# Layer-1 weight hi/lo pairs built by casting and accumulating DMAs on the gpsimd queue, with a five-pair rotation and deeper prefetch

A Trainium2 kernel in Tile, reviewed for correctness before it was run.

## The reference

~~~python
import jax, jax.numpy as jnp
from jax import lax
import numpy as np
D_MODEL = 1024
BATCH = 1
SEQ = 512
DEPTH = 2
EXPAND = 2
D_INNER = EXPAND * D_MODEL
D_POOL = D_INNER // 2
D_SB = D_INNER - D_POOL
POOL_WINDOWS = (2, 4, 8, 16)
N_POOL_GROUPS = len(POOL_WINDOWS)
POOL_GROUP = D_POOL // N_POOL_GROUPS
SB_HEAD_DIM = 64
SB_HEADS = D_SB // SB_HEAD_DIM
SB_BLOCK = 128
CONV_WIDTH = 3
D_CONV = D_INNER
D_IN_EVEN = D_POOL + 3 * D_SB + D_INNER
D_IN_ODD = 3 * D_CONV + D_INNER
N_EVEN = (DEPTH + 1) // 2
N_ODD = DEPTH // 2
EPS = 1e-6
kernel_name = "hybrid_pool_stickbreak_shortconv_adaln"
def rmsnorm(x, g):
    xf = x.astype(jnp.float32)
    y = xf * lax.rsqrt(jnp.mean(xf * xf, axis=-1, keepdims=True) + EPS)
    return (y * g.astype(jnp.float32)).astype(x.dtype)
def adaln_params(c, w, b):
    m = jax.nn.silu(c) @ w + b
    shift, scale, gate = jnp.split(m, 3, axis=-1)
    return shift[:, None, :], scale[:, None, :], gate[:, None, :]
def pool_mixer(u, w_grp, scale):
    bsz, s, _ = u.shape
    uf = u.astype(jnp.float32)
    cs = jnp.cumsum(uf, axis=1)
    pos = jnp.arange(s, dtype=jnp.float32)
    outs = []
    for gi, w in enumerate(POOL_WINDOWS):
        sl = slice(gi * POOL_GROUP, (gi + 1) * POOL_GROUP)
        cg = cs[..., sl]
        prev = jnp.pad(cg, ((0, 0), (w, 0), (0, 0)))[:, :s]
        count = jnp.minimum(pos + 1.0, float(w))[None, :, None]
        outs.append((cg - prev) / count - uf[..., sl])
    p = jnp.stack(outs, axis=2).astype(u.dtype)
    y = jnp.einsum('bsgc,gcd->bsgd', p, w_grp).reshape(bsz, s, D_POOL)
    return y * scale
def stick_breaking_attention(q, k, v):
    bsz, s, _, _ = q.shape
    qh, kh, vh = (jnp.swapaxes(t, 1, 2) for t in (q, k, v))
    inv_sqrt = 1.0 / np.sqrt(SB_HEAD_DIM).astype(np.float32)
    outs = []
    for blk in range(s // SB_BLOCK):
        q0 = blk * SB_BLOCK
        end = q0 + SB_BLOCK
        qb = qh[:, :, q0:end]
        kb = kh[:, :, :end]
        vb = vh[:, :, :end]
        z = jnp.einsum('bhqd,bhkd->bhqk', qb, kb).astype(jnp.float32) * inv_sqrt
        q_pos = jnp.arange(q0, end)[:, None]
        k_pos = jnp.arange(end)[None, :]
        causal = k_pos < q_pos
        log_fail = jnp.where(causal, -jax.nn.softplus(z), 0.0)
        after = lax.cumsum(log_fail, axis=3, reverse=True) - log_fail
        a = jnp.where(causal, jnp.exp(jax.nn.log_sigmoid(z) + after), 0.0)
        outs.append(jnp.einsum('bhqk,bhkd->bhqd', a.astype(vb.dtype), vb))
    o = jnp.concatenate(outs, axis=2)
    return jnp.swapaxes(o, 1, 2).reshape(bsz, s, SB_HEADS * SB_HEAD_DIM)
def even_mixer(h, w_in, pool_w, pool_scale, w_out):
    bsz, s, _ = h.shape
    proj = h @ w_in
    u_pool, q, k, v, gate = jnp.split(
        proj, [D_POOL, D_POOL + D_SB, D_POOL + 2 * D_SB, D_POOL + 3 * D_SB], axis=-1)
    y_pool = pool_mixer(u_pool, pool_w, pool_scale)
    shp = (bsz, s, SB_HEADS, SB_HEAD_DIM)
    y_sb = stick_breaking_attention(q.reshape(shp), k.reshape(shp), v.reshape(shp))
    y = jnp.concatenate([y_pool, y_sb], axis=-1) * jax.nn.silu(gate)
    return y @ w_out
def odd_mixer(h, w_in, conv_w, conv_b, w_out):
    s = h.shape[1]
    proj = h @ w_in
    gb, gc, u, gate = jnp.split(proj, [D_CONV, 2 * D_CONV, 3 * D_CONV], axis=-1)
    u = gc * u
    up = jnp.pad(u, ((0, 0), (CONV_WIDTH - 1, 0), (0, 0)))
    conv = conv_b + sum(up[:, j:j + s] * conv_w[j] for j in range(CONV_WIDTH))
    y = gb * conv * jax.nn.silu(gate)
    return y @ w_out
def setup_inputs(seed: int = 0) -> dict:
    key = jax.random.key(seed)
    ks = jax.random.split(key, 16)
    f32 = jnp.float32
    D = D_MODEL
    nrm = lambda k, shp, sc: jax.random.normal(k, shp, f32) * sc
    return {
        "x": nrm(ks[0], (BATCH, SEQ, D), 1.0),
        "c": nrm(ks[1], (BATCH, D), 1.0),
        "norm_g": 1.0 + nrm(ks[2], (DEPTH, D), 0.02),
        "ada_w": nrm(ks[3], (DEPTH, D, 3 * D), 0.1 * D ** -0.5),
        "ada_b": nrm(ks[4], (DEPTH, 3 * D), 0.01),
        "even_w_in": nrm(ks[5], (N_EVEN, D, D_IN_EVEN), D ** -0.5),
        "pool_w": nrm(ks[6], (N_EVEN, N_POOL_GROUPS, POOL_GROUP, POOL_GROUP), POOL_GROUP ** -0.5),
        "pool_scale": 1.0 + nrm(ks[7], (N_EVEN, D_POOL), 0.02),
        "even_w_out": nrm(ks[8], (N_EVEN, D_INNER, D), D_INNER ** -0.5),
        "odd_w_in": nrm(ks[9], (N_ODD, D, D_IN_ODD), D ** -0.5),
        "conv_w": nrm(ks[10], (N_ODD, CONV_WIDTH, D_CONV), CONV_WIDTH ** -0.5),
        "conv_b": nrm(ks[11], (N_ODD, D_CONV), 0.01),
        "odd_w_out": nrm(ks[12], (N_ODD, D_INNER, D), D_INNER ** -0.5),
        "final_g": 1.0 + nrm(ks[13], (D,), 0.02),
    }
def reference(x, c, norm_g, ada_w, ada_b, even_w_in, pool_w, pool_scale, even_w_out,
              odd_w_in, conv_w, conv_b, odd_w_out, final_g):
    for i in range(DEPTH):
        shift, scale, gate = adaln_params(c, ada_w[i], ada_b[i])
        h = rmsnorm(x, norm_g[i]) * (1.0 + scale) + shift
        j = i // 2
        if i % 2 == 0:
            y = even_mixer(h, even_w_in[j], pool_w[j], pool_scale[j], even_w_out[j])
        else:
            y = odd_mixer(h, odd_w_in[j], conv_w[j], conv_b[j], odd_w_out[j])
        x = x + ((1.0 + gate) * y).astype(x.dtype)
    return rmsnorm(x, final_g)
_drawn_inputs = setup_inputs
def setup_inputs(seed=0):
    import zlib
    import numpy as np
    out = dict(_drawn_inputs(seed))
    spreads = {}
    factors = {'ada_b': 2.971, 'pool_scale': 19.607, 'conv_b': 25.831, 'final_g': 7.533}
    for name, (base, spread) in spreads.items():
        noise = np.random.default_rng([zlib.crc32(name.encode()), seed]).standard_normal(out[name].shape)
        drawn = base * np.exp(spread * noise) if base else spread * noise
        out[name] = __import__('jax').numpy.asarray(drawn.astype(out[name].dtype))
    for name, factor in factors.items():
        out[name] = (out[name] * factor).astype(out[name].dtype)
    return out
~~~

## The kernel before

This version passed the check below.

~~~python
from contextlib import ExitStack
import concourse.bass as bass
import concourse.tile as tile
from concourse import mybir
from concourse.masks import make_identity
F32 = mybir.dt.float32
F32R = mybir.dt.float32r
AF = mybir.ActivationFunctionType
ALU = mybir.AluOpType
PSUM = bass.MemoryType.PSUM
PE = mybir.EngineType.PE
ACT = mybir.EngineType.Activation
DVE = mybir.EngineType.DVE
POOL = mybir.EngineType.Pool
SP = mybir.EngineType.SP
P = 128
S = 512
D = 1024
KT = D // P
EPS = 1e-6
WINDOWS = (2, 4, 8, 16)
PAD = 16
C_G = 0
C_B = 16
C_PS = 64
C_CW = 72
C_CB = 120
C_FG = 136
C_INV = 144
N_CST = 160
class Trunk:
    def __init__(self, ctx, tc, io):
        self.tc, self.nc, self.io = tc, tc.nc, io
        pool = lambda name, bufs, **kw: ctx.enter_context(tc.tile_pool(name=name, bufs=bufs, **kw))
        self.c1 = pool("c1", 1)
        self.wp = pool("wp", 2)
        self.yp = pool("yp", 9)
        self.ap = pool("ap", 1)
        self.tp = pool("tp", 2)
        self.pm = pool("pm", 3, space=PSUM)
        self.pz = pool("pz", 5, space=PSUM)
        self.units = []
        self.loaded = 0
        self.split_done = 0
        self.used = 0
    def t512(self, tag, n=S, bufs=2):
        return self.tp.tile([P, n], F32, tag=tag, name=tag, bufs=bufs)
    def hilo(self, hi, lo, src, eng=None, ordered=False):
        a = self.nc.scalar.copy(out=hi, in_=src)
        b = (eng or self.nc.vector).tensor_tensor(out=lo, in0=src, in1=hi.bitcast(F32), op=ALU.subtract)
        if ordered:
            self.tc.keep_in_program_order(a)
            self.tc.keep_in_program_order(b)
    def add_unit(self, src, cols=1024, lo_eng=None):
        self.units.append(dict(src=src, cols=cols, lo_eng=lo_eng, dst=None))
        return len(self.units) - 1
    def load_upto(self, n):
        while self.loaded < min(n, len(self.units)):
            u = self.units[self.loaded]
            u["raw"] = self.wp.tile([P, 1024], F32, tag="raw", name="raw", bufs=3)
            self.nc.sync.dma_start(u["raw"][:, : u["cols"]], u["src"])
            self.loaded += 1
    def split_upto(self, n, ordered=False):
        while self.split_done < min(n, len(self.units)):
            self.load_upto(self.split_done + 1)
            u = self.units[self.split_done]
            c = u["cols"]
            if u["dst"] is None:
                hi = self.wp.tile([P, 1024], F32R, tag="whi", name="whi", bufs=3)
                lo = self.wp.tile([P, 1024], F32R, tag="wlo", name="wlo", bufs=3)
            else:
                hi, lo = u["dst"]
            self.hilo(hi[:, :c], lo[:, :c], u["raw"][:, :c], u["lo_eng"], ordered)
            u["w"] = (hi, lo)
            self.split_done += 1
    def next_unit(self, ahead=2):
        i = self.used
        self.split_upto(i + 1)
        self.load_upto(i + 3)
        self.split_upto(i + 1 + ahead)
        self.load_upto(i + 4)
        self.used += 1
        return self.units[i]["w"]
    def ada_load(self, layer, part, kt, early=None):
        if early is not None:
            raw = early[:, (2 * kt + part) % 4]
        else:
            raw = self.wp.tile([P, 1024], F32, tag="araw", name="araw", bufs=3)
        self.nc.sync.dma_start(raw, self.io["ada"][layer, part * KT + kt])
        return raw
    def ada_dot(self, layer, part, kt, raw, ordered=False):
        nc = self.nc
        col = self.adacol(layer, part, kt)
        b = C_B + layer * 24 + part * KT + kt
        ins = nc.vector.tensor_tensor_reduce(
            raw, raw, self.cbc, 1.0, self.cst[:, b : b + 1], ALU.mult, ALU.add, col
        )
        if ordered:
            self.tc.keep_in_program_order(ins)
        if part == 1:
            nc.vector.scalar_tensor_tensor(
                col, col, 1.0, self.cst[:, C_G + layer * 8 + kt : C_G + layer * 8 + kt + 1], ALU.add, ALU.mult
            )
        elif part == 2:
            nc.vector.tensor_scalar_add(col, col, 1.0)
    def ada_next(self, n):
        for _ in range(min(n, len(self.ada_rest))):
            a = self.ada_rest.pop(0)
            self.ada_dot(*a, self.ada_load(*a), True)
    def adacol(self, layer, part, kt):
        i = layer * 24 + part * KT + kt
        return self.ada[:, i : i + 1]
    def square(self, kt, sl, out=None):
        sq = self.t512("t") if out is None else out
        n = sl.stop - sl.start
        self.nc.scalar.activation(sq[:, :n], self.x[kt][:, sl], AF.Square)
        return sq
    def colsum(self, ps, t, first, last):
        self.nc.tensor.matmul(ps, self.ones, t, start=first, stop=last)
    def rstd(self, ps, rs, sl):
        nc = self.nc
        n = sl.stop - sl.start
        y = rs[:, sl]
        nc.scalar.activation(y, ps, AF.Abs_reciprocal_sqrt, bias=self.eps, scale=1.0 / D)
        v = self.t512("sgp")[:, :n]
        r = self.t512("sgp")[:, :n]
        nc.scalar.activation(r, y, AF.Square)
        if n == S:
            nc.scalar.activation(v, ps, AF.Identity, bias=self.heps, scale=-0.5 / D)
        else:
            nc.vector.tensor_scalar(v, ps, -0.5 / D, -0.5 * EPS, ALU.mult, ALU.add)
        nc.vector.tensor_tensor(out=r, in0=r, in1=v, op=ALU.mult)
        nc.vector.scalar_tensor_tensor(y, r, 1.5, y, ALU.add, ALU.mult)
        return y
    def warm(self, n):
        ps = self.zbank()
        for _ in range(n):
            self.nc.tensor.matmul(ps, self.zero[:, :P], self.zero, start=True, stop=True)
    def preload_rsqrt(self, after):
        n = after.shape[0]
        self.nc.scalar.activation(self.junk[:n], after, AF.Abs_reciprocal_sqrt, bias=self.eps[:n], scale=0.0)
    def h_scale(self, layer, kt, rstd, sl):
        t = self.t512("t")[:, : sl.stop - sl.start]
        self.nc.vector.scalar_tensor_tensor(
            t, self.x[kt][:, sl], self.adacol(layer, 1, kt), rstd, ALU.mult, ALU.mult
        )
        return t
    def h_hi(self, layer, kt, t, sl):
        self.nc.scalar.activation(self.hh[kt][:, sl], t, AF.Identity, bias=self.adacol(layer, 0, kt))
    def h_lo(self, layer, kt, t, sl):
        self.nc.vector.scalar_tensor_tensor(
            self.hl[kt][:, sl], t, self.adacol(layer, 0, kt), self.hh[kt][:, sl].bitcast(F32), ALU.add, ALU.subtract
        )
    def make_h(self, layer, kt, rstd, sl):
        t = self.h_scale(layer, kt, rstd, sl)
        self.h_hi(layer, kt, t, sl)
        self.h_lo(layer, kt, t, sl)
    def mm3(self, ps, wh, wl, xh, xl, first, last):
        mm = self.nc.tensor.matmul
        mm(ps, wh, xh, start=first, stop=False)
        mm(ps, wh, xl, start=False, stop=False)
        mm(ps, wl, xh, start=False, stop=last)
    def mtile(self):
        wh, wl = self.next_unit()
        ps = self.pm.tile([P, S], F32, tag="m", name="m")
        for k in range(KT):
            c = slice(k * P, (k + 1) * P)
            self.mm3(ps, wh[:, c], wl[:, c], self.hh[k], self.hl[k], k == 0, k == KT - 1)
        return ps
    def ytile(self):
        return (
            self.yp.tile([P, S], F32R, tag="yh", name="yh"),
            self.yp.tile([P, S], F32R, tag="yl", name="yl"),
        )
    def silu_ps(self, ps, tag):
        sg = self.t512(tag)
        self.nc.scalar.activation(sg, ps, AF.Sigmoid)
        self.nc.vector.tensor_tensor(out=sg, in0=sg, in1=ps, op=ALU.mult)
        return sg
    def out_mm(self, ps, w, ys, ks, sl=slice(0, S), n=8):
        wh, wl = w
        for k in ks:
            c = slice(k * P, (k + 1) * P)
            yh, yl = ys[k]
            self.mm3(ps[:, sl], wh[:, c], wl[:, c], yh[:, sl], yl[:, sl], k == 0, k == n - 1)
    def x_add(self, layer, mt, ps, sl=slice(0, S)):
        x = self.x[mt][:, sl]
        self.nc.vector.scalar_tensor_tensor(x, ps[:, sl], self.adacol(layer, 2, mt), x, ALU.mult, ALU.add)
    def mbank(self):
        return self.pm.tile([P, S], F32, tag="m", name="m")
    def zbank(self):
        return self.pz.tile([P, S], F32, tag="z", name="zb")
    def outproj(self, layer, ys, hook=None):
        for mt in range(8):
            w = self.next_unit()
            ps = self.mbank()
            self.out_mm(ps, w, ys, range(8))
            self.x_add(layer, mt, ps)
            if hook:
                hook(mt)
    def outproj_norm(self, layer, ys, late=None):
        acc = []
        full, ha, hb = slice(0, S), slice(0, 256), slice(256, S)
        def post(mt, ps):
            self.x_add(layer, mt, ps)
            if mt == 0:
                acc.append(self.square(mt, full, self.t512("yt", bufs=1)))
            else:
                sq = self.square(mt, full)
                self.nc.vector.tensor_tensor(out=acc[0], in0=acc[0], in1=sq, op=ALU.add)
        first = 0
        if late:
            w0, w1 = self.next_unit(), self.next_unit(1)
            p0, p1 = self.mbank(), self.mbank()
            early = (0, 1, 4, 5, 6)
            self.out_mm(p0, w0, ys, early)
            late()
            self.out_mm(p1, w1, ys, early)
            for ks in ((2, 3), (7,)):
                self.out_mm(p0, w0, ys, ks)
                self.out_mm(p1, w1, ys, ks)
            post(0, p0)
            post(1, p1)
            first = 2
        for mt in range(first, 6):
            w = self.next_unit()
            ps = self.mbank()
            self.out_mm(ps, w, ys, range(8))
            post(mt, ps)
        w6, w7 = self.next_unit(), self.next_unit(4)
        p6, p7 = self.mbank(), self.mbank()
        rs = self.t512("u", S + PAD, 1)
        acc = acc[0]
        def post6(sl):
            self.x_add(layer, 6, p6, sl)
            sq = self.square(6, sl, self.t512("u0", S + PAD, 1))[:, :256]
            self.nc.vector.tensor_tensor(out=acc[:, sl], in0=acc[:, sl], in1=sq, op=ALU.add)
        def post7(sl):
            self.x_add(layer, 7, p7, sl)
            return self.square(7, sl, self.t512("u1", S + PAD, 1))[:, :256]
        def stats(sl, sq):
            ps = self.zbank()[:, :256]
            self.colsum(ps, acc[:, sl], True, False)
            self.colsum(ps, sq, False, True)
            return self.rstd(ps, rs, sl)
        self.out_mm(p6, w6, ys, range(8), ha)
        post6(ha)
        self.out_mm(p7, w7, ys, range(8), ha)
        sq = post7(ha)
        self.out_mm(p6, w6, ys, range(5), hb)
        ra = stats(ha, sq)
        self.out_mm(p6, w6, ys, range(5, 8), hb)
        post6(hb)
        self.out_mm(p7, w7, ys, range(8), hb)
        sq = post7(hb)
        return ra, lambda: stats(hb, sq)
    def qk_post(self, ps, which):
        nc = self.nc
        lo_half, hi_half = slice(0, 64), slice(64, 128)
        ap = self.ap
        if which == "q":
            qe = ap.tile([P, S], F32R, tag="qe", name="qe")
            qo = ap.tile([P, S], F32R, tag="qo", name="qo")
            nc.scalar.copy(out=qe[lo_half], in_=ps[lo_half])
            nc.scalar.copy(out=qo[hi_half], in_=ps[hi_half])
            nc.vector.tensor_tensor(out=qe[hi_half], in0=ps[lo_half], in1=qe[lo_half].bitcast(F32), op=ALU.subtract)
            nc.vector.tensor_tensor(out=qo[lo_half], in0=ps[hi_half], in1=qo[hi_half].bitcast(F32), op=ALU.subtract)
            self.q = (qe, qo)
        else:
            ks = []
            for own, oth, s in ((lo_half, hi_half, "e"), (hi_half, lo_half, "o")):
                kh = ap.tile([P, S], F32R, tag="kh" + s, name="kh" + s)
                kl = self.kl[s]
                nc.scalar.copy(out=kh[own], in_=ps[own])
                nc.scalar.copy(out=kh[oth], in_=ps[own])
                nc.vector.tensor_tensor(out=kl[own], in0=ps[own], in1=kh[own].bitcast(F32), op=ALU.subtract)
                ks.append((kh, kl))
            self.k = ks
    ZOFF = {3: 0, 2: 512, 0: 896, 1: 1024}
    TOFF = {0: 0, 1: 512, 3: 896, 2: 1024}
    def attn_z(self, par):
        nc = self.nc
        q = self.q[par]
        kh, kl = self.k[par]
        sw = self.ap.tile([P, 1280], F32, tag="s", name="s", bufs=2)
        fw = self.ap.tile([P, 1280], F32, tag="f", name="f", bufs=2)
        for blocks in ((3,), (2, 0), (1,)):
            ps = self.pz.tile([P, S], F32, tag="z", name="z")
            o0 = self.ZOFF[blocks[0]]
            for i in blocks:
                n = (i + 1) * P
                o = self.ZOFF[i] - o0
                qs = q[:, i * P : (i + 1) * P]
                nc.tensor.matmul(ps[:, o : o + n], qs, kh[:, :n], start=True, stop=False)
                nc.tensor.matmul(ps[:, o : o + n], qs, kl[:, :n], start=False, stop=True)
            w = sum((i + 1) * P for i in blocks)
            nc.scalar.activation(fw[:, o0 : o0 + w], ps[:, :w], AF.Sigmoid, scale=-0.125)
            nc.scalar.activation(sw[:, o0 : o0 + w], ps[:, :w], AF.Sigmoid, scale=0.125)
            for i in blocks:
                n = (i + 1) * P
                o = self.ZOFF[i]
                d = slice(o + i * P, o + n)
                nc.gpsimd.affine_select(
                    out=sw[:, d], in_=sw[:, d], pattern=[[-1, P]], compare_op=ALU.is_gt,
                    fill=0.0, base=0, channel_multiplier=1,
                )
                r = fw[:, o : o + n][:, ::-1]
                nc.vector.tensor_tensor_scan(r, r, self.mask[:, S - n :][:, ::-1], 1.0, ALU.mult, ALU.max)
        nc.vector.tensor_tensor(out=sw[:, :1279], in0=sw[:, :1279], in1=fw[:, 1:], op=ALU.mult)
        return sw
    def attn_t(self, sw):
        nc = self.nc
        ah = self.ap.tile([P, 1280], F32R, tag="ah", name="ah")
        al = self.ap.tile([P, 1280], F32R, tag="al", name="al")
        for cols in ((0,), (1, 3), (2,)):
            ps = self.pz.tile([P, S], F32, tag="z", name="z")
            o0 = self.TOFF[cols[0]]
            for kb in cols:
                for i in range(kb, 4):
                    so = self.ZOFF[i] + kb * P
                    do = self.TOFF[kb] + (i - kb) * P - o0
                    nc.tensor.transpose(ps[:, do : do + P], sw[:, so : so + P], self.ident)
            w = sum((4 - kb) * P for kb in cols)
            self.hilo(ah[:, o0 : o0 + w], al[:, o0 : o0 + w], ps[:, :w])
        return ah, al
    def attn_av(self, head, a):
        vs = self.vs
        ps = self.pm.tile([P, S], F32, tag="m", name="av")
        c = (head % 8) * P
        for n, t in enumerate(a):
            for kb in range(4):
                o = self.TOFF[kb]
                w = (4 - kb) * P
                self.nc.tensor.matmul(
                    ps[:, kb * P :], vs[:, kb, c : c + P], t[:, o : o + w],
                    start=(n == 0 and kb == 0), stop=(n == 1 and kb == 3),
                )
        return ps
    def av_post(self, par, ps, yt):
        nc = self.nc
        own = slice(0, 64) if par == 0 else slice(64, 128)
        oth = slice(64, 128) if par == 0 else slice(0, 64)
        nc.scalar.copy(out=yt[own], in_=ps[oth])
        nc.vector.tensor_tensor(out=yt[own], in0=ps[own], in1=yt[own], op=ALU.add)
    def v_post(self, ps, tb):
        nc = self.nc
        d = self.vs[:, tb].rearrange("p (g c) -> p g c", c=256)
        sp = ps.rearrange("p (g c) -> p g c", c=128)
        nc.scalar.copy(out=d[:, :, 0:64], in_=sp[:, :, 0:64])
        nc.scalar.copy(out=d[:, :, 192:256], in_=sp[:, :, 64:128])
        nc.vector.tensor_tensor(
            out=d[:, :, 64:128], in0=sp[:, :, 0:64], in1=d[:, :, 0:64].bitcast(F32), op=ALU.subtract
        )
        nc.vector.tensor_tensor(
            out=d[:, :, 128:192], in0=sp[:, :, 64:128], in1=d[:, :, 192:256].bitcast(F32), op=ALU.subtract
        )
    def pool_u(self, ps, j):
        nc = self.nc
        w = WINDOWS[j // 2]
        N = S + PAD
        u = self.t512("u", N, 1)
        nc.gpsimd.memset(u[:, :PAD], 0.0)
        nc.scalar.copy(out=u[:, PAD:], in_=ps)
        s, sh, n = u, 1, 0
        while sh < w:
            nx = self.t512("u%d" % (n % 2), N, 1)
            lo = 2 * sh - 1
            nc.vector.tensor_tensor(out=nx[:, lo:], in0=s[:, lo:], in1=s[:, lo - sh : N - sh], op=ALU.add)
            s, sh, n = nx, sh * 2, n + 1
        p = self.t512("t2")
        nc.vector.scalar_tensor_tensor(p, s[:, PAD:], 1.0 / w, u[:, PAD:], ALU.mult, ALU.subtract)
        inv = self.cst[:, C_INV : C_INV + w]
        nc.vector.tensor_tensor(out=s[:, PAD : PAD + w], in0=s[:, PAD : PAD + w], in1=inv, op=ALU.mult)
        nc.vector.tensor_tensor(out=p[:, :w], in0=s[:, PAD : PAD + w], in1=u[:, PAD : PAD + w], op=ALU.subtract)
        h, l = self.ytile()
        self.hilo(h, l, p)
        return h, l
    def pool_group(self, g, ps_in, sgs):
        nc = self.nc
        ys = []
        wh, wl = self.next_unit()
        for m in range(2):
            ps = self.zbank()
            for k in range(2):
                c = slice(k * 256 + m * P, k * 256 + (m + 1) * P)
                self.mm3(ps, wh[:, c], wl[:, c], ps_in[k][0], ps_in[k][1], k == 0, k == 1)
            t = self.t512("t")
            j = 2 * g + m
            nc.vector.scalar_tensor_tensor(
                t, ps, self.cst[:, C_PS + j : C_PS + j + 1], sgs[m], ALU.mult, ALU.mult
            )
            y = self.ytile()
            self.hilo(y[0], y[1], t)
            ys.append(y)
        return ys
    def run(self):
        nc, io, tc = self.nc, self.io, self.tc
        c1 = self.c1
        self.crow = self.wp.tile([P, 1024], F32, tag="araw", name="crow", bufs=3)[0:1]
        nc.sync.dma_start(self.crow, io["c"])
        self.x = [c1.tile([P, S], F32, name="x%d" % k) for k in range(KT)]
        for k in range(KT):
            nc.sync.dma_start(self.x[k], io["x"][k])
        self.ident = c1.tile([P, P], F32, name="ident")
        make_identity(nc, self.ident)
        self.ones = c1.tile([P, P], F32, name="ones")
        nc.vector.memset(self.ones, 1.0)
        self.zero = self.ap.tile([P, S], mybir.dt.bfloat16, tag="ah", name="zero")
        nc.gpsimd.memset(self.zero, 0.0)
        self.mask = c1.tile([P, S], mybir.dt.bfloat16, name="mask")
        nc.vector.memset(self.mask, 0.0)
        nc.gpsimd.affine_select(
            out=self.mask[:, S - P :], in_=self.mask[:, S - P :], pattern=[[-1, P]], compare_op=ALU.is_gt,
            fill=1.0, base=0, channel_multiplier=1,
        )
        small = c1.tile([P, 52], F32, name="small")
        self.ada, self.eps, self.heps, self.junk = small[:, :48], small[:, 48:49], small[:, 49:50], small[:, 50:51]
        nc.vector.memset(self.eps, EPS)
        nc.vector.memset(self.heps, -0.5 * EPS)
        self.cst = c1.tile([P, N_CST], F32, name="cst")
        self.cbc = c1.tile([P, D], F32, name="cbc")
        self.hh = [c1.tile([P, S], F32R, name="hh%d" % k) for k in range(KT)]
        self.hl = [c1.tile([P, S], F32R, name="hl%d" % k) for k in range(KT)]
        with tc.manual_schedule(engines={PE, SP}):
            self.layer0()
            self.layer1()
    POOLS = (6, 7, 4, 5, 2, 3, 0, 1)
    def plan_l0(self):
        io = self.io
        for k in range(KT):
            self.add_unit(io["w0s"][k], 896, self.nc.gpsimd)
        self.seq = []
        base = {"u": 0, "q": 8, "k": 16, "gp": 24, "ga": 32}
        def m(kind, j):
            self.seq.append((kind, j))
            self.add_unit(io["w0m"][base[kind] + j])
        def pg(g):
            self.seq.append(("pg", g))
            self.add_unit(io["pw"][g], 512)
        for p in range(8):
            if p:
                m("q", p), m("k", p)
                if p in (2, 4):
                    pg(self.POOLS[p - 1] // 2)
                m("ga", p)
            m("u", self.POOLS[p])
            if p == 7:
                pg(1)
            m("gp", self.POOLS[p])
            if p == 4:
                self.seq.append(("v", 1))
                for i in range(4):
                    self.add_unit(io["w0v"][i])
                self.seq.append(("out", 0))
                for mt in range(8):
                    self.add_unit(io["w0o"][mt, 0])
        pg(0)
        self.seq.append(("out", 1))
        for mt in range(8):
            self.add_unit(io["w0o"][mt, 1])
    def start(self):
        nc, io = self.nc, self.io
        full = slice(0, S)
        crow = self.crow
        sg = self.ap.tile([P, 1024], F32, tag="s", name="csg", bufs=2)[0:1]
        nc.scalar.activation(sg, crow, AF.Sigmoid)
        self.preload_rsqrt(sg[0:1, 0:1])
        nc.vector.tensor_tensor(out=crow, in0=crow, in1=sg, op=ALU.mult)
        self.warm(12)
        pc = [self.mbank() for _ in range(2)]
        for i in range(2):
            nc.tensor.matmul(pc[i], self.ones[0:1, :], crow[:, i * 512 : (i + 1) * 512], start=True, stop=True)
        ps = self.zbank()
        sqs = [self.ap.tile([P, 2, S], F32, tag="sf"[i % 2], name="sq", bufs=2) for i in range(4)]
        for k in range(KT):
            sq = self.square(k, full, sqs[k // 2][:, k % 2])
            if k in (0, 2, 4):
                acc = sq
            else:
                (nc.gpsimd if k < 4 else nc.vector).tensor_tensor(out=acc, in0=acc, in1=sq, op=ALU.add)
            if k in (1, 3, 7):
                self.colsum(ps, acc, k == 1, k == 7)
        self.warm(22)
        for i in range(2):
            nc.scalar.copy(out=self.cbc[:, i * 512 : (i + 1) * 512], in_=pc[i])
        nc.sync.dma_start(self.cst, io["cst"])
        ring = self.ap.tile([P, 4, 1024], F32, tag="vs", name="ring")
        raws = {}
        def load(part, k):
            if k < KT:
                raws[part, k] = self.ada_load(0, part, k, ring)
        def dot(part, k):
            if k < KT:
                self.ada_dot(0, part, k, raws[part, k])
        load(1, 0), load(0, 0)
        self.load_upto(1)
        load(1, 1), load(0, 1)
        self.load_upto(2)
        dot(1, 0)
        dot(0, 0)
        rstd = self.rstd(ps, self.t512("u", S + PAD, 1), full)
        pv = [self.zbank() for _ in range(4)]
        pq = [self.zbank(), self.mbank(), self.mbank()]
        for k in range(KT):
            t = self.h_scale(0, k, rstd, full)
            if k:
                dot(0, k)
            self.split_upto(k + 1)
            self.h_hi(0, k, t, full)
            dot(1, k + 1)
            self.h_lo(0, k, t, full)
            load(1, k + 2), load(0, k + 2)
            self.load_upto(k + 3)
            wh, wl = self.next_unit(0)
            f, l = k == 0, k == KT - 1
            mm = nc.tensor.matmul
            tok = [slice(tb * P, (tb + 1) * P) for tb in range(4)]
            col = [slice(512 + i * P, 512 + (i + 1) * P) for i in range(3)]
            hh, hl = self.hh[k], self.hl[k]
            for n, (h, w) in enumerate(((hh, wh), (hl, wh), (hh, wl))):
                for ps, c in zip(pv, tok):
                    mm(ps, h[:, c], w[:, :512], start=f and n == 0, stop=l and n == 2)
                for ps, c in zip(pq, col):
                    mm(ps, w[:, c], h, start=f and n == 0, stop=l and n == 2)
        return pv, pq
    def layer0(self):
        nc, io = self.nc, self.io
        self.plan_l0()
        self.plan_l1()
        with self.tc.manual_schedule(engines={ACT, DVE, POOL}):
            pv, pq = self.start()
        self.vs = self.ap.tile([P, 4, 1024], F32R, tag="vs", name="vs")
        self.kl = {}
        for e, z in (("e", slice(64, P)), ("o", slice(0, 64))):
            self.kl[e] = self.ap.tile([P, S], F32R, tag="kl" + e, name="kl" + e)
            nc.vector.memset(self.kl[e][z].bitcast(F32), 0.0)
        self.qk_post(pq[0], "q")
        self.qk_post(pq[1], "k")
        for tb in range(2):
            self.v_post(pv[tb], tb)
        sga = {0: self.silu_ps(pq[2], "sga")}
        for tb in range(2, 4):
            self.v_post(pv[tb], tb)
        self.ada_rest = [(0, 2, k) for k in range(KT)] + [(1, pt, k) for pt in range(3) for k in range(KT)]
        ya, yp, pin, sgp = {}, {}, {}, {}
        st = {}
        def tr(p, par):
            st["a"] = self.attn_t(st.pop(("s", p, par)))
        def av(p, par):
            if par == 0:
                st["yt"] = self.t512("yt", bufs=1)
            aps = self.attn_av(2 * p + par, st["a"])
            self.av_post(par, aps, st["yt"])
            if par == 1:
                t = self.t512("t")
                nc.vector.tensor_tensor(out=t, in0=st["yt"], in1=sga.pop(p), op=ALU.mult)
                ya[p] = self.ytile()
                self.hilo(ya[p][0], ya[p][1], t)
        def z(p, par):
            st[("s", p, par)] = self.attn_z(par)
        p = 0
        for kind, j in self.seq:
            if kind == "q":
                p = j
                self.qk_post(self.mtile(), "q")
                tr(j - 1, 0)
            elif kind == "k":
                self.qk_post(self.mtile(), "k")
                av(j - 1, 0)
                tr(j - 1, 1)
            elif kind == "pg":
                yp[2 * j], yp[2 * j + 1] = self.pool_group(
                    j, (pin[2 * j], pin[2 * j + 1]), (sgp[2 * j], sgp[2 * j + 1])
                )
                if j == 1:
                    tr(7, 0)
            elif kind == "ga":
                sga[j] = self.silu_ps(self.mtile(), "sga")
                z(j, 0)
            elif kind == "u":
                pin[j] = self.pool_u(self.mtile(), j)
                if p == 0:
                    z(0, 0)
                else:
                    z(p, 1)
                    av(p - 1, 1)
            elif kind == "gp":
                sgp[j] = self.silu_ps(self.mtile(), "sgp")
                if p == 0:
                    z(0, 1)
                elif p == 7:
                    av(7, 0)
                    tr(7, 1)
            elif kind == "v":
                self.vs = self.ap.tile([P, 4, 1024], F32R, tag="vs", name="vs")
                pv = [self.zbank() for _ in range(4)]
                for i in range(4):
                    self.ada_next(2)
                    wh, wl = self.next_unit()
                    for kk in range(2):
                        k = 2 * i + kk
                        wc = slice(kk * 512, (kk + 1) * 512)
                        for tb in range(4):
                            c = slice(tb * P, (tb + 1) * P)
                            self.mm3v(
                                pv[tb], self.hh[k][:, c], self.hl[k][:, c], wh[:, wc], wl[:, wc], k == 0, k == KT - 1
                            )
                for tb in range(4):
                    self.v_post(pv[tb], tb)
            else:
                if j == 0:
                    ys = [yp[i] for i in self.POOLS[:4]] + [ya[i] for i in range(4)]
                    self.outproj(0, ys, lambda mt: self.ada_next(2))
                else:
                    def late():
                        av(7, 1)
                        ys[7] = ya[7]
                        self.preload_rsqrt(st["yt"][:, 0:1])
                        vs = self.ap.tile([P, 4, 1024], F32R, tag="vs", name="vw")
                        for i in range(2):
                            self.units[self.l1_first + i]["dst"] = (vs[:, 2 * i], vs[:, 2 * i + 1])
                        self.units[self.l1_first + 3]["dst"] = tuple(
                            self.ap.tile([P, 1024], F32R, tag=t, name="vw") for t in ("ah", "al")
                        )
                    ys = [yp[i] for i in self.POOLS[4:]] + [ya[4 + i] for i in range(3)] + [None]
                    self.ra, self.second = self.outproj_norm(0, ys, late)
    def mm3v(self, ps, hh, hl, wh, wl, first, last):
        mm = self.nc.tensor.matmul
        mm(ps, hh, wh, start=first, stop=False)
        mm(ps, hh, wl, start=False, stop=False)
        mm(ps, hl, wh, start=False, stop=last)
    def plan_l1(self):
        io = self.io
        self.l1_first = len(self.units)
        for g in range(2):
            for j in range(8 * g, 8 * g + 8):
                for part in (1, 2, 3, 0):
                    self.add_unit(io["w1m"][part * 16 + j])
            for mt in range(8):
                self.add_unit(io["w1o"][mt, g])
    def layer1(self):
        nc = self.nc
        ha, hb = slice(0, 256), slice(256, S)
        ra = self.ra
        ws = [self.next_unit(0) for _ in range(4)]
        pj = [self.mbank() for _ in range(2)] + [self.zbank() for _ in range(2)]
        for half, sl in enumerate((ha, hb)):
            for k in range(KT):
                self.make_h(1, k, ra, sl)
                c = slice(k * P, (k + 1) * P)
                for (wh, wl), ps in zip(ws, pj):
                    self.mm3(ps[:, sl], wh[:, c], wl[:, c], self.hh[k][:, sl], self.hl[k][:, sl], k == 0, k == KT - 1)
                if half == 0 and k == 2:
                    rb = self.second()
                if half == 1 and k < 4 and k % 2:
                    self.split_upto(self.used + k // 2 + 1, True)
            ra = rb
        ys = []
        for j in range(16):
            get = (lambda: pj.pop(0)) if j == 0 else self.mtile
            pc = get()
            gc = self.t512("t")
            nc.scalar.copy(out=gc, in_=pc)
            pu = get()
            cu = self.t512("u", S + PAD, 1)
            nc.gpsimd.memset(cu[:, :PAD], 0.0)
            nc.vector.tensor_tensor(out=cu[:, PAD:], in0=pu, in1=gc, op=ALU.mult)
            acc = self.t512("t2")
            wc = lambda i: self.cst[:, C_CW + i * 16 + j : C_CW + i * 16 + j + 1]
            nc.vector.tensor_scalar(
                acc, cu[:, PAD:], wc(2), self.cst[:, C_CB + j : C_CB + j + 1], ALU.mult, ALU.add
            )
            for i in (1, 0):
                o = PAD - 2 + i
                nc.vector.scalar_tensor_tensor(acc, cu[:, o : o + S], wc(i), acc, ALU.mult, ALU.add)
            pg = get()
            sg = self.t512("sga")
            nc.scalar.activation(sg, pg, AF.Silu)
            pb = get()
            nc.vector.tensor_tensor(out=acc, in0=acc, in1=pb, op=ALU.mult)
            nc.vector.tensor_tensor(out=acc, in0=acc, in1=sg, op=ALU.mult)
            y = self.ytile()
            self.hilo(y[0], y[1], acc)
            ys.append(y)
            self.ada_next(1)
            if j == 7:
                self.outproj(1, ys)
                ys = []
        self.preload_rsqrt(sg[:, 0:1])
        ra, second = self.outproj_norm(1, ys)
        fg = lambda k: self.cst[:, C_FG + k : C_FG + k + 1]
        def scale(k, sl):
            x = self.x[k][:, sl]
            nc.scalar.activation(x, x, AF.Copy, scale=fg(k))
        for half, sl in enumerate((ha, hb)):
            gps = (2, 3, 4, 5, 6) if half == 0 else (3, 4, 5)
            tags = (("khe", "kho", "kle", "klo"), ("qe", "qo", "s", "f"))[half]
            o = [self.ap.tile([P, 2, 256], F32, tag=t, name="o", bufs=2 if t in "sf" else 1) for t in tags]
            for k in gps:
                scale(k, sl)
            if half:
                ra = second()
            for k in (0, 3, 1, 4, 2, 5, 6, 7):
                d, x = o[k // 2][:, k % 2], self.x[k][:, sl]
                if k in gps:
                    nc.gpsimd.tensor_tensor(out=d, in0=x, in1=ra, op=ALU.mult)
                else:
                    nc.vector.scalar_tensor_tensor(d, x, fg(k), ra, ALU.mult, ALU.mult)
            for q in range(4):
                (nc.scalar if half and q > 1 else nc.sync).dma_start(self.io["out"][half, q], o[q])
def _layout(inp):
    import numpy as np
    f = lambda n: np.asarray(inp[n])
    col = lambda a, n: a.reshape(n, P).T
    mt = lambda w, n: w.reshape(KT, P, n, P).transpose(2, 1, 0, 3).reshape(n, P, KT * P)
    a = {}
    a["x"] = f("x")[0].T.reshape(KT, P, S)
    a["c"] = f("c")
    a["ada"] = f("ada_w").transpose(0, 2, 1).reshape(2, 24, P, D)
    w0 = f("even_w_in")[0]
    v = w0[:, 3072:4096]
    sel = np.concatenate([w0[:, :3072], w0[:, 4096:]], axis=1)
    a["w0m"] = mt(sel, 40)
    a["w0s"] = np.concatenate(
        [v[:, :512], w0[:, 1024:1152], w0[:, 2048:2176], w0[:, 5120:5248]], axis=1
    ).reshape(KT, P, 896)
    a["w0v"] = v[:, 512:].reshape(4, 2, P, 512).transpose(0, 2, 1, 3).reshape(4, P, 1024)
    wo = lambda w: w.reshape(16, P, 8, P).transpose(2, 1, 0, 3)
    w0o = wo(f("even_w_out")[0])
    pools = list(Trunk.POOLS)
    order = pools[:4] + [8, 9, 10, 11] + pools[4:] + [12, 13, 14, 15]
    a["w0o"] = w0o[:, :, order].reshape(8, P, 2, 1024).transpose(0, 2, 1, 3)
    a["pw"] = f("pool_w")[0].reshape(4, 2, P, 256).transpose(0, 2, 1, 3).reshape(4, P, 512)
    a["w1m"] = mt(f("odd_w_in")[0], 64)
    a["w1o"] = wo(f("odd_w_out")[0]).reshape(8, P, 2, 1024).transpose(0, 2, 1, 3)
    inv = np.broadcast_to((1.0 / np.arange(1, 17)).astype(np.float32), (P, 16))
    a["cst"] = np.concatenate(
        [
            col(f("norm_g"), 16), col(f("ada_b"), 48), col(f("pool_scale"), 8), col(f("conv_w"), 48),
            col(f("conv_b"), 16), col(f("final_g"), 8), inv,
        ],
        axis=1,
    )
    return {k: np.ascontiguousarray(t) for k, t in a.items()}
def kernel(**inputs):
    import numpy as np
    import concourse.bacc as bacc
    from concourse.bass_utils import run_bass_kernel_spmd
    nc = bacc.Bacc("TRN2", target_bir_lowering=False, num_devices=1, dynamic_dma_scratch_size=1024)
    a = _layout(inputs)
    arrays = {"in_" + k: v for k, v in a.items()}
    io = {
        k: nc.dram_tensor("in_" + k, v.shape, mybir.dt.from_np(v.dtype), kind="ExternalInput").ap()
        for k, v in a.items()
    }
    io["out"] = nc.dram_tensor("out", (2, 4, P, 2, 256), F32, kind="ExternalOutput").ap()
    with tile.TileContext(nc) as tc:
        with ExitStack() as ctx:
            Trunk(ctx, tc, io).run()
    r = run_bass_kernel_spmd(nc, [arrays], core_ids=[0])
    o = np.asarray(r.results[0]["out"]).transpose(0, 4, 1, 3, 2)
    return np.ascontiguousarray(o).reshape(1, S, D)
~~~

## The change

The change takes the layer-1 weight split off the vector engine. From the fifth layer-1 unit on, a gpsimd DMA casts the fp32 weights straight into the float32r high part. ScalarE writes its negative into the low part, and a second gpsimd DMA adds the fp32 weights there. The attention tags `s` and `f`, idle in layer 1, supply two more pairs, so prefetch can run one unit deeper.

~~~diff
--- before.py
+++ after.py
@@ -40,8 +40,9 @@
         self.pm = pool("pm", 3, space=PSUM)
         self.pz = pool("pz", 5, space=PSUM)
         self.units = []
         self.loaded = 0
+        self.far_pairs = 0
         self.split_done = 0
         self.used = 0
     def t512(self, tag, n=S, bufs=2):
         return self.tp.tile([P, n], F32, tag=tag, name=tag, bufs=bufs)
@@ -53,33 +54,48 @@
             self.tc.keep_in_program_order(b)
     def add_unit(self, src, cols=1024, lo_eng=None):
         self.units.append(dict(src=src, cols=cols, lo_eng=lo_eng, dst=None))
         return len(self.units) - 1
+    def wpair(self):
+        return tuple(self.wp.tile([P, 1024], F32R, tag=t, name=t, bufs=3) for t in ("whi", "wlo"))
+    def wpair_far(self):
+        self.far_pairs += 1
+        if self.far_pairs % 5 < 3:
+            return self.wpair()
+        return tuple(self.ap.tile([P, 1280], F32R, tag=t, name="w" + t, bufs=2) for t in "sf")
     def load_upto(self, n):
         while self.loaded < min(n, len(self.units)):
             u = self.units[self.loaded]
+            if self.loaded >= self.by_dma:
+                u["w"] = u["dst"] or self.wpair_far()
+                self.nc.gpsimd.dma_start(u["w"][0][:, : u["cols"]], u["src"])
+                self.loaded += 1
+                continue
             u["raw"] = self.wp.tile([P, 1024], F32, tag="raw", name="raw", bufs=3)
             self.nc.sync.dma_start(u["raw"][:, : u["cols"]], u["src"])
             self.loaded += 1
     def split_upto(self, n, ordered=False):
         while self.split_done < min(n, len(self.units)):
             self.load_upto(self.split_done + 1)
             u = self.units[self.split_done]
             c = u["cols"]
-            if u["dst"] is None:
-                hi = self.wp.tile([P, 1024], F32R, tag="whi", name="whi", bufs=3)
-                lo = self.wp.tile([P, 1024], F32R, tag="wlo", name="wlo", bufs=3)
-            else:
-                hi, lo = u["dst"]
+            if self.split_done >= self.by_dma:
+                hi, lo = u["w"]
+                self.nc.scalar.activation(lo[:, :c], hi[:, :c].bitcast(F32), AF.Copy, scale=-1.0)
+                self.nc.gpsimd.dma_start(lo[:, :c], u["src"], accum_op=ALU.add)
+                self.split_done += 1
+                continue
+            hi, lo = u["dst"] or self.wpair()
             self.hilo(hi[:, :c], lo[:, :c], u["raw"][:, :c], u["lo_eng"], ordered)
             u["w"] = (hi, lo)
             self.split_done += 1
     def next_unit(self, ahead=2):
         i = self.used
         self.split_upto(i + 1)
         self.load_upto(i + 3)
-        self.split_upto(i + 1 + ahead)
-        self.load_upto(i + 4)
+        far = i + 1 + ahead >= self.by_dma
+        self.split_upto(i + 1 + ahead + far)
+        self.load_upto(i + 4 + far)
         self.used += 1
         return self.units[i]["w"]
     def ada_load(self, layer, part, kt, early=None):
         if early is not None:
@@ -631,8 +647,9 @@
         mm(ps, hl, wh, start=False, stop=last)
     def plan_l1(self):
         io = self.io
         self.l1_first = len(self.units)
+        self.by_dma = self.l1_first + 4
         for g in range(2):
             for j in range(8 * g, 8 * g + 8):
                 for part in (1, 2, 3, 0):
                     self.add_unit(io["w1m"][part * 16 + j])
~~~

## The check

The check is the build for the chip, then a run in the instruction-level simulator with its race detector on. The run must end, and the outputs must be finite and agree with the reference within bounds. The ways it can end:

A. it passes
B. a data race: two accesses to the same memory (SBUF, PSUM or DRAM) that nothing orders, a PSUM bank conflict among them
C. a semaphore race: a wait that different increments can meet, or an increment or clear that is not ordered with a wait and can change what the wait sees
D. deadlock or hang: instructions wait on each other for ever, whether the build finds the cycle, the simulator stops, or the run times out
E. NaN or inf turns up in an output or on the way
F. wrong values: finite, but they differ from the reference by more than the check allows
G. a read of memory that was never written or still holds another tile's data, or an access out of bounds
H. the build refuses the kernel: no space, an operand or instruction that the hardware rules do not allow, or a check of the builder such as low-precision accumulation
I. the chip stops the program with an error

## The review, before the run

**Arithmetic of the split (least trusted).** The high part comes from `self.nc.gpsimd.dma_start(u["w"][0]..., u["src"])`, a float32 to float32r cast. The Trainium skill's DMA page allows casts and accumulation only on the gpsimd queue, and counts any float32r destination as a cast. Both DMAs are on that queue.

ScalarE then writes `-hi` with `AF.Copy, scale=-1.0`, which is exact because `hi` is already rounded. `accum_op=ALU.add` should leave round(src − hi), the value the old `hilo` produced.

This holds if the accumulate adds in fp32 and rounds on the write. If the source were cast to float32r before the add, `lo` would be zero and the `wl·xh` term would vanish, which is a precision loss (F). A builder rule against accumulating with unequal dtypes would be H. No line in the kernel settles either point.

**Order within one pair.** The chain is hi DMA, ACT read of `hi` and write of `lo`, accumulate DMA on `lo`, then matmuls. All accesses go through tile views, so Tile sees a RAW or WAW edge at every step. The DRAM source is only read. No race found.

**Slots.** Let L = `l1_first`, so `by_dma` = L+4. `far_pairs` runs 1, 2 → `whi`/`wlo`; 3, 4 → `s`/`f`; 5, 6, 7 → `whi`/`wlo`; 8, 9 → `s`/`f`. That is three and two per five units, matching bufs 3 and 2.

In steady state `next_unit` for unit i splits through i+3 and loads through i+4, so five high parts are live. Unit i+5 is first loaded in the next call, after the matmuls of unit i have been traced.

**Transition from layer 0.** For `next_unit(4)` at i = L−1, `far` is L+4 >= L+4, true. `split_upto(L+5)` therefore also builds unit L+4. At that point `whi` holds units L−2, L−1 and L+2. Units L, L+1 and L+3 use `dst`.

L+4 therefore waits for the last `w6` matmuls, which come later in the code but do not need L+4. ACT and Pool are not under manual scheduling there, so the scheduler can place the delayed writes after that release. No cycle.

**Layer-1 start.** The four `next_unit(0)` calls load up to L+7. `whi` holds L+2, L+4, L+5, and `s` holds L+6, L+7. That is exactly three and two. L+8 takes the slot of L+2 once the `ws` matmuls finish. `split_upto(self.used + k // 2 + 1, True)` finds L+4 done and then splits L+5. The dropped ordering flag has no correctness role.

**Sharing `s` and `f`.** The attention tiles are first written earlier in the code and finish with `tr(7, 1)`. The second output half takes one `s` and one `f` tile after the last matmuls. Sizes agree at 1280 four-byte words. Only the first 1024 columns are written and read, so nothing unwritten is reached.

**Raw path.** Units below L+4 still load through `raw` and `hilo`. `by_dma` is set in `plan_l1`, before `start` makes the first load. `dst` is assigned only to L, L+1 and L+3, so the far path never meets it. `min(n, len(self.units))` bounds the extra look-ahead at the end.

**Descriptor scratch.** `dynamic_dma_scratch_size=1024` was harmless while nothing used software descriptors. A [128, 1024] transfer has 128 contiguous 4 KiB rows, 8 data descriptors plus one completion per engine. The skill's DMA page gives 16 bytes per descriptor, so about 144 bytes per ring are needed. If the setting is 1024 bytes per partition, several transfers fit. Two read streams for the accumulate would still fit.

**Shapes and engines.** `[:, :c]` slices match the sources, as all far units have 1024 columns. ScalarE `Copy` needs no new table set. No PSUM access changes, and the accumulation groups in `mm3` are untouched.

Chances: A 64%, B 3%, C 1%, D 6%, E 1%, F 10%, G 2%, H 12%, I 1%.

Forecast: A

## The result

The version passed the check. It also gave the right result on a Trainium2 chip.

## An earlier try

An earlier version of this change was refused by the build:

~~~text
ValueError: Not enough space for pool "tp" with 24.1875 kb per partition, max_allocated=0 in MemoryType.SB. There was 10 kb per partition left
  Pool allocated at kernel.py:34
  line 769, in kernel: with ExitStack() as ctx:
~~~

From that version to this one:

~~~diff
--- before.py
+++ after.py
@@ -41,6 +41,7 @@
         self.pz = pool("pz", 5, space=PSUM)
         self.units = []
         self.loaded = 0
+        self.far_pairs = 0
         self.split_done = 0
         self.used = 0
     def t512(self, tag, n=S, bufs=2):
@@ -55,12 +56,17 @@
         self.units.append(dict(src=src, cols=cols, lo_eng=lo_eng, dst=None))
         return len(self.units) - 1
     def wpair(self):
-        return tuple(self.wp.tile([P, 1024], F32R, tag=t, name=t, bufs=5) for t in ("whi", "wlo"))
+        return tuple(self.wp.tile([P, 1024], F32R, tag=t, name=t, bufs=3) for t in ("whi", "wlo"))
+    def wpair_far(self):
+        self.far_pairs += 1
+        if self.far_pairs % 5 < 3:
+            return self.wpair()
+        return tuple(self.ap.tile([P, 1280], F32R, tag=t, name="w" + t, bufs=2) for t in "sf")
     def load_upto(self, n):
         while self.loaded < min(n, len(self.units)):
             u = self.units[self.loaded]
             if self.loaded >= self.by_dma:
-                u["w"] = u["dst"] or self.wpair()
+                u["w"] = u["dst"] or self.wpair_far()
                 self.nc.gpsimd.dma_start(u["w"][0][:, : u["cols"]], u["src"])
                 self.loaded += 1
                 continue
~~~

## Why

Space is one point the evidence decides directly. The earlier try gave both `whi` and `wlo` five slots, and the build refused it: `tp` wanted 24.1875 kb and 10 kb was left. Going back to `bufs=3` frees 2 tags × 2 slots × 4 KiB = 16 KiB, so about 26 kb is left for 24.1875. The two missing pairs come from `tag=t, name="w" + t, bufs=2` for `s` and `f`. These slots already existed at 1280 four-byte words, so no pool grows over the version that passed.

The rotation fits those slots. With L = `l1_first`, far pairs 1 and 2 (units L+4, L+5) use `whi`/`wlo`, 3 and 4 (L+6, L+7) use `s`/`f`, and 5 (L+8) returns to `whi`/`wlo`. After the four `next_unit(0)` calls, `whi` holds L+2, L+4 and L+5. The call for unit L+4 loads L+8 into the slot of L+2, whose matmuls are already traced. From then on unit i+5 takes the slot of unit i, in the first call after the matmuls of i were traced.

The tightest spot is `w6, w7 = self.next_unit(), self.next_unit(4)` in layer 0. The second call also builds L+4, whose high part needs the slot of L−2, which is `w6`. In code order the hi DMA and the ScalarE negation of L+4 come first. The squares for `stats(ha, sq)` follow, then its column-sum matmuls, and then the last `w6` matmuls, `self.out_mm(p6, w6, ys, range(5, 8), hb)`. The early DMA waits for those last matmuls.

PE keeps program order there, but ScalarE and Pool do not: their `manual_schedule` covers only `self.start()`. The scheduler can let the squares go ahead of the negation. Had ScalarE also kept program order, the negation would block the squares, the squares the column sums, and the column sums the `w6` matmuls that free the slot. That would be a deadlock (not run).

Within a pair each step touches bytes of the previous one. The hi DMA writes `hi`; `activation(lo[:, :c], hi[:, :c].bitcast(F32), AF.Copy, scale=-1.0)` reads it and writes `lo`; the `accum_op=ALU.add` DMA updates `lo`; the matmuls read both. Every access goes through tile views, so dependency tracking orders them. Issuing the accumulate before the negation would add onto unwritten bytes or an earlier pair's (not run).

Negating `hi` loses nothing, so an accumulate that adds in fp32 should leave round(src − hi). The build accepted both DMAs on the gpsimd queue, and the outputs agreed in the simulator and on a chip.

Some things stay open. No run shows `lo` itself, and none shows whether the check would catch `lo` equal to zero, so correct outputs do not prove the residual exact. The headroom in `dynamic_dma_scratch_size=1024` was not measured; the runs show only that it was enough. Nothing shown says whether the kernel became faster.

## On a chip

The chip run gave the right result, which covers this program's cast and accumulate as executed there. The Trainium skill's page "DMA: Bandwidth & Descriptors" says nothing holds the destination bytes between an accumulate's read and its write, so safety rests on the completion waits around each `lo` tile. How descriptor generation on GpSimd behaves under other timing against VectorE is covered by no run shown.

## The review in hindsight

The forecast was right. The deciding step was counting live pairs against slots, three in `whi`/`wlo` and two in `s`/`f`, and then following `next_unit(4)` to the point where L+4 waits for the last `w6` matmuls. The review closed that wait by noting that ScalarE and Pool are not under manual scheduling there. It stopped short of naming the column sums in `stats(ha, sq)`, which stand on PE before those matmuls and need ScalarE's squares. They are the reason free order on ScalarE matters.

One real gap is the space budget. The review gave H 12% and named H only for a possible dtype rule; on space it only noted that the tile sizes agree. It did not say that no `bufs` count or tile size grew over the passing version, which closes the space question by reading. The earlier try failed on exactly that. Its doubt about rounding inside the accumulate was fair, since no line in the kernel settles it.

## What to carry to other kernels

When prefetch is made deeper, count the added slots in bytes against what the pools leave; five slots instead of three on two tags was enough to be refused here. Reusing idle tags adds no space if neither their tile size nor their slot count grows; check also that the rotation matches each tag's slot count, including the tiles still held at the changeover. Where a write is traced before the last reader of the slot it needs, check that no engine on the path to that reader is held in program order behind the write.
